# A change to a kernel

A Trainium2 kernel in raw Bass. Each change is traced through the code before it is run; then its result is given, and at the end why.

## The inputs

From the reference program:

~~~python
D_MODEL = 1024
BATCH = 1
SEQ = 128
DEPTH = 2
DEC_BATCH = 1
DEC_SEQ = 1024
PAST_LEN = 128
GRID_W = 64
MLA_HEADS = 6
MLA_Q_RANK = 384
MLA_KV_RANK = 256
MLA_NOPE_DIM = 64
MLA_ROPE_DIM = 32
MLA_V_DIM = 64
MLA_QK_DIM = MLA_NOPE_DIM + MLA_ROPE_DIM
MLA_WIDTH = MLA_HEADS * MLA_V_DIM
FNET_GROUPS = 4
FNET_GROUP_DIM = 64
FNET_WIDTH = FNET_GROUPS * FNET_GROUP_DIM
GQA_HEADS = 6
GQA_KV_HEADS = 2
GQA_HEAD_DIM = 64
GQA_GROUP = GQA_HEADS // GQA_KV_HEADS
GQA_WIDTH = GQA_HEADS * GQA_HEAD_DIM
MIX_WIDTH = MLA_WIDTH + FNET_WIDTH + GQA_WIDTH
IN_SIZES = (MLA_Q_RANK, MLA_KV_RANK, MLA_ROPE_DIM, FNET_WIDTH,
            GQA_WIDTH, GQA_KV_HEADS * GQA_HEAD_DIM, GQA_KV_HEADS * GQA_HEAD_DIM)
IN_WIDTH = sum(IN_SIZES)
D_FF = -(-8 * D_MODEL // (3 * 256)) * 256
ROPE_THETA = 10000.0
EPS = 1e-6
Q_BLOCK = 128
kernel_name = "hybrid_mla_fnet_gqa_diffusion_step"
~~~

The reference program's inputs, by name, type and shape:

~~~text
x_prompt: float32 [1, 128, 1024]
x_sample: float32 [1, 1024, 1024]
cache_mla_ckv: float32 [1, 2, 128, 256]
cache_mla_krope: float32 [1, 2, 128, 32]
cache_gqa_k: float32 [1, 2, 128, 2, 64]
cache_gqa_v: float32 [1, 2, 128, 2, 64]
c: float32 [1, 1024]
c_ctx: float32 [1024]
w_ada: float32 [2, 1024, 6144]
b_ada: float32 [2, 6144]
g_norm1: float32 [2, 1024]
g_norm2: float32 [2, 1024]
w_in: float32 [2, 1024, 1568]
g_q_a: float32 [2, 384]
w_q_up: float32 [2, 384, 576]
g_kv_a: float32 [2, 256]
w_kv_up: float32 [2, 256, 768]
g_q_head: float32 [2, 64]
g_k_head: float32 [2, 64]
w_out: float32 [2, 1024, 1024]
w_ffn_gate: float32 [2, 1024, 2816]
w_ffn_up: float32 [2, 1024, 2816]
w_ffn_down: float32 [2, 2816, 1024]
g_final: float32 [1024]
~~~

## The kernel

This version passes the check below. Parts that the changes do not touch are left out, as marked.

~~~python
from contextlib import ExitStack
import numpy as np
import concourse.bass as bass
from concourse import mybir
F32 = mybir.dt.float32
F32R = mybir.dt.float32r
ALU = mybir.AluOpType
ACT = mybir.ActivationFunctionType
AX_X = mybir.AxisListType.X
P = 128
D_MODEL, DEPTH, EPS = 1024, 2, 1e-6
CTX, LAT, PAST = 128, 1024, 128
T = CTX + LAT
KEYS = CTX + PAST + LAT
KT = KEYS // P
DK = D_MODEL // P
G, GW = 3, T // 3
# ... lines 18 to 20 left out
CHUNKS = D_FF // (2 * P)
MLA_SCALE = (NOPE + ROPE) ** -0.5
# ... lines 23 to 29 stand in the diff
N_IN, N_DFT, N_QUP, N_KVUP, N_OUT, N_FFN = len(IN_TILES), 2 * (LAT // P), 3, 2, DK, 6 * CHUNKS
U_DFT = N_IN
U_QUP = U_DFT + N_DFT
U_KVUP = U_QUP + N_QUP
U_OUT = U_KVUP + N_KVUP
U_FFN = U_OUT + N_OUT
UNITS = U_FFN + N_FFN
RING, STAGES = 6, 3
# ... lines 38 to 46 left out
E_V = E_QUP + 5 * G
E_K = E_V + KT
KGW, KG = KEYS // 4, 4
# ... lines 50 to 58 left out
R_USES = []
# ... lines 60 to 70 left out
    total, after = [0] * slots, []
# ... lines 72 to 80 left out
TILES, GROUPS = 18, 10
LAST_OF_GROUP = [9 * h + e for h in range(2) for e in (1, 3, 5, 7, 8)]
PAIRS = HEADS
PREP_AT = (3, 5, 7)
T_CHUNKS = [(0, 3), (3, 4), (7, 2)]
V_ORDER = [0] + list(range(2, KT)) + [1]
# ... lines 87 to 98 stand in the diff
    ctx = ExitStack()
    with ctx:
# ... lines 101 to 105 left out
        at = [0]
        def place(name, shape, dt, offset):
            return nc.alloc_sbuf_tensor_at(name, shape, dt, offset=base + offset)
        def keep(name, shape, dt=F32):
            size = int(np.prod(shape[1:])) * 4
            size += -size % 32
            at[0] += size
            return place(name, shape, dt, at[0] - size)
        x = keep("x", [P, DK, T])
# ... lines 115 to 120 stand in the diff
        rs = keep("rs", [P, 3, GW])
        nt = keep("nt", [P, 3, GW])
        probs = place("probs", [P, 2, T], F32, rs_at)
        act_lo = place("act_lo", [P, 2, T], F32R, rs_at)
        ident = keep("ident", [P, P])
        ones = keep("ones", [P, P])
        head_ones = keep("head_ones", [P, P])
# ... lines 128 to 133 stand in the diff
        chan_hi = keep("chan_hi", [P, 256], F32R)
        chan_lo = keep("chan_lo", [P, 256], F32R)
        cseq_hi = keep("cseq_hi", [P, 2, P], F32R)
        cseq_lo = keep("cseq_lo", [P, 2, P], F32R)
        eps_t = keep("eps_t", [P, 8])
        neg_max = keep("neg_max", [P, TILES])
        exp_sum = keep("exp_sum", [P, TILES])
        exp_inv = keep("exp_inv", [P, TILES])
        ph = at[0]
        def phase(first, *tensors):
            got, off = [], ph + first
            for name, shape, dt in tensors:
                got.append(place(name, shape, dt, off))
                off += int(np.prod(shape[1:])) * 4
            assert off <= room, (tensors[-1][0], off - room)
            return got
# ... lines 150 to 153 left out
        ev_q, u_raw, u_hi, u_lo, a_hi, a_lo, r_raw, r_out = phase(
            0, ("ev_q", [P, EV_SLOTS, GW], F32), ("u_raw", [P, 2, T], F32), ("u_hi", [P, 2, T], F32R),
            ("u_lo", [P, 2, T], F32R), ("a_hi", [P, 9, 512], F32R), ("a_lo", [P, 9, 512], F32R),
            ("r_raw", [P, 2, 4, GW], F32), ("r_out", [P, RO_SLOTS, GW], F32))
        cache_t = place("cache_t", [P, 2, P], F32, rs_at + 3 * GW * 4)
        cq_raw, cq_hi, cq_lo, ckv_hi, ckv_lo, nat_out = phase(
# ... lines 160 to 176 stand in the diff
            return nc.dram_tensor(name, shape, F32, kind="Internal").ap()
        s_in = dram("s_in", (SCR_ROWS, T))
# ... lines 179 to 189 left out
        def sem(name):
            return ctx.enter_context(nc.semaphore(name))
# ... lines 192 to 197 left out
        lay_ready, sq_used = sem("lay_ready"), sem("sq_used")
# ... lines 199 to 210 left out
        gv_copied = sem("gv_copied")
        tr_mm, tr_ev = sem("tr_mm"), sem("tr_ev")
        q_loaded, k_loaded, v_loaded = sem("q_loaded"), sem("k_loaded"), sem("v_loaded")
        prep_hi, prep_q, prep_k, prep_v = sem("prep_hi"), sem("prep_q"), sem("prep_k"), sem("prep_v")
# ... lines 215 to 221 stand in the diff
        gate_mm, up_mm, silu_done, act_f, act_h, act_done = (
            sem("gate_mm"), sem("up_mm"), sem("silu_done"), sem("act_f"), sem("act_h"), sem("act_done"))
        down_mm, down_add = sem("down_mm"), sem("down_add")
        pre_loaded, pre_const, pre_ident, pre_tr, pre_vec, pre_silu, pre_tab = (
            sem("pre_loaded"), sem("pre_const"), sem("pre_ident"), sem("pre_tr"), sem("pre_vec"), sem("pre_silu"),
            sem("pre_tab"))
# ... lines 228 to 233 stand in the diff
        w_in_v = a["w_in"].rearrange("l (k p) n -> l p k n", p=P)
        w_q_up_v = a["w_q_up"].rearrange("l (k p) (h n) -> l k p h n", p=P, h=HEADS)
        w_kv_up_v = a["w_kv_up"].rearrange("l (k p) (h c n) -> l k c p h n", p=P, h=HEADS, c=2)
        w_out_v = a["w_out"].rearrange("l (k p) n -> l p k n", p=P)
# ... lines 238 to 243 stand in the diff
            return slice(g * GW, (g + 1) * GW)
# ... lines 245 to 251 left out
        def s_place(s):
            return ps_flat[:, 1536 * (s % 2):1536 * (s % 2) + T]
        def t_place(r, c):
            return [(3 * ((r + 1) % 2) + 2, P), (6, 0), (7, 256)][c]
# ... lines 256 to 269 left out
        def settle(eng):
            eng.sem_inc(settled[eng], 1)
        @block.sync
        def _(sp):
# ... lines 274 to 290 left out
            sp.dma_start(tab_in[:, 0:256], a["t_chan"]).then_inc(pre_loaded, 16)
            sp.dma_start(tab_in[:, 256:512], a["t_ctx"]).then_inc(pre_loaded, 16)
            for i in range(9):
                if i >= 2:
# ... lines 295 to 306 stand in the diff
                    sp.wait_ge(unit_split, l * UNITS + u + 1)
                    settle(sp)
                    dst = w_in_st[:, s, c0:c1 or unit_width(u)]
                    if dst_shape:
                        dst = dst.rearrange("p (k n) -> p k n", n=dst_shape)
# ... lines 312 to 394 left out
                sp.dma_start(cache_in[:, 288:416], a["cache_gqa_k"][0, l].rearrange("t h d -> t (h d)"))\
# ... lines 396 to 402 stand in the diff
                    .then_inc(cache_stored, 16)
                sp.dma_start(s_kr[:, CTX:CTX + PAST], cache_t[0:ROPE, 0, :]).then_inc(cache_stored, 16)
# ... lines 405 to 440 left out
                def store_o(p, pi, g):
                    sp.wait_ge(o_done, pi * GROUPS + g + 1)
                    settle(sp)
                    row = p if g < 5 else 10 + p
# ... lines 445 to 460 stand in the diff
                pair(5, 1, last=True)
                sp.wait_ge(o_stored, (l + 1) * PAIRS * GROUPS * 16)
                for i in range(G * DK):
                    g, k = divmod(i, DK)
# ... lines 465 to 471 stand in the diff
                        s = (U_FFN + j) % STAGES
                        sp.wait_ge(unit_split, l * UNITS + c * 6 + U_FFN + j + 1)
                        if j < 4:
                            src = (w_gate_v, w_up_v)[j % 2][l, c, j // 2]
                            dst = w_in_st[:, s, :].rearrange("p (k n) -> p k n", n=P)
                        else:
                            src = w_down_v[l, c, j - 4]
                            dst = w_in_st[:, s, :].rearrange("p (k n) -> p k n", n=512)
# ... lines 480 to 491 left out
        def _(pool):
# ... lines 493 to 496 left out
            with pool.Fori(0, DEPTH) as l:
# ... lines 498 to 508 left out
                def split_unit(u):
                    s, st, w = u % RING, u % STAGES, unit_width(u)
                    pool.wait_ge(unit_loaded[st], l * (STAGE_LOADS[st] * 16) + loads_through(u) * 16)
                    wait_slot_used(u - RING)
                    if U_DFT <= u < U_QUP:
                        pool.wait_ge(dft_hi, l * N_DFT + u - U_DFT + 1)
                    else:
                        n = l * (UNITS - N_DFT) + (u if u < U_DFT else u - N_DFT)
                        settle(pool)
                        pool.tensor_copy(w_hi[:, s, 0:w], w_in_st[:, st, 0:w]).then_inc(unit_hi, 1)
                        pool.wait_ge(unit_hi, n + 1)
                    pool.tensor_tensor(w_lo[:, s, 0:w], w_in_st[:, st, 0:w], w_hi[:, s, 0:w].bitcast(F32),
                                       ALU.subtract).then_inc(unit_split, 1)
# ... lines 522 to 530 left out
                            .then_inc(nx_mul, 1)
# ... lines 532 to 538 stand in the diff
                        pool.wait_ge(prep_hi, y * 3 + 1)
                        if mla:
                            ins = pool.tensor_tensor(mq_lo[0:96, :], qst[0:96, :], mq_hi[0:96, :].bitcast(F32),
                                                     ALU.subtract)
                        else:
                            pool.wait_ge(p_done, tiles_done)
                            ins = pool.tensor_tensor(gq2[64:P, :], qst[64:P, :], gq2[64:P, :].bitcast(F32),
# ... lines 546 to 561 left out
                def pair(p, last=False):
                    pi = l * PAIRS + p
                    steps = [low_steps(False, pi * 2 + 1), () if last else low_steps(True, pi * 2 + 2)]
                    for s in range(TILES):
                        pool.wait_ge(inv_done, pi * TILES + s + 1)
                        settle(pool)
                        n = P if is_ctx(s) else T
                        pool.tensor_scalar(probs[:, s % 2, 0:n], probs[:, s % 2, 0:n], exp_inv[:, s:s + 1], 1.0,
# ... lines 570 to 581 stand in the diff
                    split_unit(u)
                with pool.Fori(1, CHUNKS) as c:
# ... lines 584 to 605 left out
        def _(act):
# ... lines 607 to 636 left out
            with act.Fori(0, DEPTH) as l:
# ... lines 638 to 754 left out
                for e in range(E_V, EVJ):
                    evacuate(e, ev_q, e % 4, P, GW if e < E_K else KGW)
                    store_ev(e, ev_q)
                    if e == E_V + 6:
                        for r in range(R_NORMED, R_NORMED + 3):
# ... lines 760 to 796 stand in the diff
                    for j in range(6):
# ... lines 798 to 815 left out
        def _(dve):
# ... lines 817 to 835 left out
            for i in range(9):
                dve.wait_ge(x_tr, 2 * i + 2)
# ... lines 838 to 853 stand in the diff
                dve.wait_ge(stat_y0, stat + 1)
# ... lines 855 to 869 left out
            with dve.Fori(0, DEPTH) as l:
                steps = [0]
                def link(ins):
# ... lines 873 to 879 stand in the diff
                nc.vector.tensor_copy(lvec[:, 9:17], vecs[:, 16:32].rearrange("p (l k) -> p l k", l=DEPTH)[:, l])
                link(nc.vector.tensor_copy(lvec[:, 17:25],
# ... lines 882 to 893 stand in the diff
# ... lines 894 to 912 left out
                def r_job(r):
# ... lines 914 to 921 left out
                    for n, (r_, i, k) in enumerate(R_USES):
# ... lines 923 to 928 left out
                        if kind in ("cq", "ckv"):
# ... lines 930 to 932 left out
                            if kind == "ckv":
# ... lines 934 to 937 left out
                                for c0, c1, k0 in key_pieces(g):
                                    k1 = k0 + c1 - c0
                                    ins = nc.vector.tensor_tensor(ckv_lo[:, i, k0:k1], out[:, c0:c1],
# ... lines 941 to 993 left out
                for i, (c0, w) in enumerate(((0, P), (P, P), (256, ROPE), (288, P))):
# ... lines 995 to 997 left out
# ... lines 998 to 1004 stand in the diff
                    def q_high():
                        dve.wait_ge(q_loaded, (y + 1) * 32)
                        dve.wait_ge(s_mm, tiles_done)
# ... lines 1008 to 1011 left out
                    def v_high():
                        dve.wait_ge(v_loaded, (y + 1) * 16)
                        dve.wait_ge(pv_mm, groups_done)
                        nc.vector.tensor_copy(v2[:, :, 0:VD], vst[:, :, :]).then_inc(prep_hi, 1)
# ... lines 1016 to 1044 stand in the diff
                                dve.wait_ge(pt_hi_done, pi * PAIR_CHUNKS + chunk_no(r, c) + 1)
                                nc.vector.tensor_tensor(
                                    pt_lo[:, b, k0:k0 + n, q0:q0 + P],
# ... lines 1048 to 1056 stand in the diff
                    nc.vector.tensor_copy(h_hi[:, k, cols(g)], wk[:, i % 4, :]).then_inc(mix_hi, 1)
# ... lines 1058 to 1060 left out
                def add_gated(m, g, gate, bank, done):
                    for c, c0, c1 in halves(g):
                        ins = nc.vector.scalar_tensor_tensor(
# ... lines 1064 to 1100 left out
        def _(pe):
            def mm3(out, wh, wl, xh, xl, first, last):
                nc.tensor.matmul(out, wh, xh, start=first, stop=False)
                nc.tensor.matmul(out, wh, xl, start=False, stop=False)
                return nc.tensor.matmul(out, wl, xh, start=False, stop=last)
# ... lines 1106 to 1110 left out
            for i in range(9):
                pe.wait_ge(x_loaded[i % 2], (i // 2 + 1) * 16)
                for half in range(2):
                    pe.wait_ge((x_ev_act, x_ev_dve)[half], i)
                    for j in range(4):
                        k = 4 * half + j
                        ins = nc.tensor.transpose(ps[:, half, j * P:(j + 1) * P], x_in[:, i % 2, k * P:(k + 1) * P],
# ... lines 1118 to 1135 stand in the diff
                    pe.wait_ge(sq_done, n0 + i + 1)
                    nc.tensor.matmul(ps[:, 5 + g, 0:GW], ones[:, :], wk[:, i % 4, :], start=(k == 0),
                                     stop=(k == DK - 1)).then_inc(sq_used, 1)
            with pe.Fori(0, DEPTH) as l:
# ... lines 1140 to 1250 left out
                for i, w in enumerate((P, P, ROPE, P)):
                    pe.wait_ge(tr_ev, l * 8 + 3 + i)
                    settle(pe)
                    nc.tensor.transpose(ps[:, 6 + i % 2, 0:w], ctx_in[0:w, i, :], ident[0:w, 0:w]).then_inc(tr_mm, 1)
# ... lines 1255 to 1322 stand in the diff
                    for g in range(G):
# ... lines 1324 to 1426 left out
    for name, shape in _OUTS:
# ... lines 1428 to 1431 left out
~~~

## The check

Each version is built for the chip and then run in the instruction-level simulator with its race detector on. The run must end, and the outputs must be finite and agree with the reference within bounds. A version can fail by a data race, a semaphore race, a deadlock, NaN or inf, wrong values, a read of memory that it has not written, or a refusal by the build. The simulator fills memory that was never written with NaN and refuses most reads of bytes that still belong to an earlier tile.

## Change 1, to the kernel above

~~~diff
--- before.py
+++ after.py
@@ -23,7 +23,7 @@
 GQA_SCALE = VD ** -0.5
 GRID_W = 64
 PRE_LOADS = 22
-DVE_STEPS = 49
+DVE_STEPS = 51
 IN_TILES = [("u", 672, 128), ("u", 800, 128), ("cq", 0, 128), ("cq", 128, 128), ("cq", 256, 128),
             ("ckv", 384, 128), ("ckv", 512, 128), ("kr", 640, 32), ("gk", 1312, 128), ("gv", 1440, 128),
             ("gq", 928, 128), ("gq", 1056, 128), ("gq", 1184, 128)]
@@ -87,12 +87,26 @@
 def is_ctx(s):
     return s % 9 == 8
 def chunk_no(s, c=0):
+    if s < 0:
+        return chunk_no(s + TILES, c) - PAIR_CHUNKS
     return 25 * (s // 9) + 3 * (s % 9) + c
 def chunks_of(s):
     return [(0, 0, 1)] if is_ctx(s) else [(c, k0, n) for c, (k0, n) in enumerate(T_CHUNKS)]
 def chunks_through(s):
     return chunk_no(s) + len(chunks_of(s))
 PAIR_CHUNKS = 50
+def products_at(s, first, last):
+    if s - 4 in LAST_OF_GROUP:
+        return LAST_OF_GROUP.index(s - 4)
+    if not first and s + TILES - 4 in LAST_OF_GROUP:
+        return LAST_OF_GROUP.index(s + TILES - 4) - GROUPS
+    return None
+def steps_of(last):
+    return range(2, TILES + (4 if last else 2))
+ADA_FIRST = 16
+ADA_OWN = [8, 6, 6, 6, 6]
+ADA_NEXT = [0, 4, 4, 4, 4]
+assert ADA_FIRST + sum(ADA_OWN) == 48 and sum(ADA_NEXT) == ADA_FIRST
 def group_of(s):
     return 5 * (s // 9) + (s % 9) // 2
 def build(nc, a, o):
@@ -115,6 +129,7 @@
         w_hi = keep("w_hi", [P, RING, 1024], F32R)
         w_lo = keep("w_lo", [P, RING, 1024], F32R)
         w_in_st = keep("w_stage", [P, STAGES, 1024])
+        ada_buf = place("ada_buf", [P, 2 * RING, DK, P], F32, at[0] - (2 * RING + STAGES) * 4096)
         wk = keep("wk", [P, 4, GW])
         kst = place("kst", [P, KEYS], F32, at[0] - 4 * GW * 4)
         rs_at = at[0]
@@ -128,6 +143,7 @@
         mod = keep("mod", [P, DEPTH * 48, 2])
         vecs = keep("vecs", [P, 80])
         lmod = keep("lmod", [P, 48, 2])
+        b_ada_t = keep("b_ada_t", [P, 96])
         lvec = keep("lvec", [P, 32])
         gs = keep("gs", [P, 2, DK, 2])
         silu_c = keep("silu_c", [P, 2, DK])
@@ -160,17 +176,16 @@
             EVB, ("cq_raw", [P, 3, T], F32), ("cq_hi", [P, 3, T], F32R), ("cq_lo", [P, 3, T], F32R),
             ("ckv_hi", [P, 2, KEYS], F32R), ("ckv_lo", [P, 2, KEYS], F32R), ("nat_out", [P, 416], F32))
         cache_in, ctx_in = phase(EVB, ("cache_in", [P, 416], F32), ("ctx_in", [P, 4, P], F32))
-        qst, vst, mq_hi, mq_lo, mk_hi, mk_lo, mv, gq2, gk2, gk_lo, gv2, pt_hi, pt_lo, o_bot, o_sum = phase(
+        qst, vst, mq_hi, mq_lo, mk_hi, mk_lo, mv, gq2, gk2, gk_lo, gv2, pt_hi, pt_lo, o_both, o_sum = phase(
             0, ("qst", [P, T], F32), ("vst", [P, KT, VD], F32), ("mq_hi", [P, T], F32R), ("mq_lo", [P, T], F32R),
             ("mk_hi", [P, KEYS], F32R), ("mk_lo", [P, KEYS], F32R), ("mv", [P, KT, P], F32R),
             ("gq2", [P, T], F32R), ("gk2", [P, KEYS], F32R), ("gk_lo", [P, KEYS], F32R), ("gv2", [P, KT, P], F32R),
             ("pt_hi", [P, 2, 9, 256], F32R), ("pt_lo", [P, 2, 9, 256], F32R),
-            ("o_bot", [P, 256], F32), ("o_sum", [P, 256], F32))
+            ("o_both", [P, 256], F32), ("o_sum", [P, 256], F32))
         ADA_SLOTS = 4
-        ada_w, vec_rows, ada_rows, c_in, tab_in, x_in = phase(
+        ada_w, vec_rows, ada_rows, tab_in, x_in = phase(
             0, ("ada_w", [P, ADA_SLOTS, DK, 512], F32), ("vec_rows", [80, P], F32), ("ada_rows", [96, P], F32),
-            ("b_ada_t", [P, 96], F32), ("tab_in", [P, 512], F32), ("x_in", [P, 2, D_MODEL], F32))
-        b_ada_t = c_in
+            ("tab_in", [P, 512], F32), ("x_in", [P, 2, D_MODEL], F32))
         y_out, = phase(0, ("y_out", [P, 2, D_MODEL], F32))
         ps = ctx.enter_context(nc.psum_tensor("ps", [P, 8, 512], F32))
         def dram(name, shape):
@@ -215,7 +230,7 @@
         s_mm, max_done, exp_done, inv_done, p_done = (
             sem("s_mm"), sem("max_done"), sem("exp_done"), sem("inv_done"), sem("p_done"))
         t_mm, pt_hi_done, pt_lo_done = sem("t_mm"), sem("pt_hi_done"), sem("pt_lo_done")
-        pv_mm, bot_done, o_done, o_stored = sem("pv_mm"), sem("bot_done"), sem("o_done"), sem("o_stored")
+        pv_mm, both_done, o_done, o_stored = sem("pv_mm"), sem("both_done"), sem("o_done"), sem("o_stored")
         mix_loaded = [sem(f"mix_loaded{i}") for i in range(4)]
         mix_hi, mix_split = sem("mix_hi"), sem("mix_split")
         out_mm, out_add = sem("out_mm"), sem("out_add")
@@ -228,6 +243,7 @@
         x_loaded = [sem(f"x_loaded{i}") for i in range(2)]
         x_tr, x_ev_act, x_ev_dve = sem("x_tr"), sem("x_ev_act"), sem("x_ev_dve")
         ada_loaded = [sem(f"ada_loaded{i}") for i in range(ADA_SLOTS)]
+        late_loaded, late_mm, late_ev = sem("late_loaded"), sem("late_mm"), sem("late_ev")
         ada_mm, ada_ev = sem("ada_mm"), sem("ada_ev")
         y_mod, y_tr, y_ev_act, y_ev_dve = sem("y_mod"), sem("y_tr"), sem("y_ev_act"), sem("y_ev_dve")
         y_stored = [sem(f"y_stored{i}") for i in range(2)]
@@ -238,6 +254,7 @@
         w_gate_v = a["w_ffn_gate"].rearrange("l (k p) (c t n) -> l c t p k n", p=P, t=2, n=P)
         w_up_v = a["w_ffn_up"].rearrange("l (k p) (c t n) -> l c t p k n", p=P, t=2, n=P)
         w_down_v = a["w_ffn_down"].rearrange("l (c k p) (h n) -> l c h p k n", k=2, p=P, h=2)
+        w_ada_u = a["w_ada"].rearrange("l (k p) (u n) -> l u p k n", p=P, n=P)
         w_ada_v = a["w_ada"].rearrange("l (k p) (q n) -> l q p k n", p=P, n=512)
         mix_v = s_mix.rearrange("h r t -> (h r) t")
         def cols(g):
@@ -295,12 +312,8 @@
                     sp.wait_ge(x_tr, 2 * (i - 1))
                 src = a["x_prompt"][0] if i == 0 else a["x_sample"][0, (i - 1) * P:i * P, :]
                 sp.dma_start(x_in[:, i % 2, :], src).then_inc(x_loaded[i % 2], 16)
-            for l in range(DEPTH):
-                for q in range(12):
-                    n = 12 * l + q
-                    if n >= ADA_SLOTS:
-                        sp.wait_ge(ada_mm, n - ADA_SLOTS + 1)
-                    sp.dma_start(ada_w[:, n % ADA_SLOTS, :, :], w_ada_v[l, q]).then_inc(ada_loaded[n % ADA_SLOTS], 16)
+            for q in range(ADA_FIRST // 4):
+                sp.dma_start(ada_w[:, q, :, :], w_ada_v[0, q]).then_inc(ada_loaded[q], 16)
             with sp.Fori(0, DEPTH) as l:
                 def load_unit(u, src, dst_shape=None, c0=0, c1=None):
                     s = u % STAGES
@@ -396,7 +409,7 @@
                     .then_inc(cache_loaded, 16)
                 for r in range(R_NORMED, len(R_JOBS)):
                     load_r(r)
-                for m in range(4):
+                for m in range(STAGES):
                     load_unit(U_OUT + m, w_out_v[l, :, :, m * P:(m + 1) * P], P)
                 sp.wait_ge(tr_ev, l * 8 + 4)
                 sp.dma_start(s_gk[:, :, CTX:CTX + PAST].rearrange("h r t -> (h r) t"), cache_t[:, 1, :])\
@@ -445,16 +458,32 @@
                     c0, n = (0, CTX) if g % 5 == 4 else (CTX + 256 * (g % 5), 256)
                     sp.dma_start(s_mix[row, :, c0:c0 + n], o_sum[0:64, 0:n]).then_inc(o_stored, 16)
                 load_mla(0, l * 12)
-                def pair(p, kv, last=False):
+                def load_ada(p, windows, own, own0, nxt):
+                    sp.wait_ge(late_mm, l * 5 + windows)
+                    settle(sp)
+                    for j in range(own):
+                        sp.dma_start(ada_buf[:, j, :, :], w_ada_u[l, own0 + j]).then_inc(late_loaded, 16)
+                    for j in range(nxt):
+                        sp.dma_start(ada_buf[:, own + j, :, :], w_ada_u[DEPTH - 1, (p - 1) * nxt + j])\
+                            .then_inc(late_loaded, 16)
+                def pair(p, kv, first=False, last=False):
                     pi = l * PAIRS + p
                     load_gqa(p, kv, pi * 2 + 1)
+                    if first:
+                        load_ada(p, 0, 8, ADA_FIRST, 0)
+                    else:
+                        for g in range(GROUPS - 2, GROUPS):
+                            store_o(p - 1, pi - 1, g)
+                        if not last:
+                            load_ada(p, p, 6, ADA_FIRST + 8 + (p - 1) * 6, 4)
                     for g in range(3):
                         store_o(p, pi, g)
                     if not last:
                         load_mla(p + 1, pi * 2 + 2)
-                    for g in range(3, GROUPS):
+                    for g in range(3, GROUPS if last else GROUPS - 2):
                         store_o(p, pi, g)
-                with sp.Fori(0, 3) as p:
+                pair(0, 0, first=True)
+                with sp.Fori(1, 3) as p:
                     pair(p, 0)
                 with sp.Fori(3, 5) as p:
                     pair(p, 1)
@@ -465,7 +494,7 @@
                     if i >= 4:
                         sp.wait_ge(mix_split, l * G * DK + i - 3)
                     sp.dma_start(wk[:, i % 4, :], mix_v[k * P:(k + 1) * P, cols(g)]).then_inc(mix_loaded[i % 4], 16)
-                for m in range(4, N_OUT):
+                for m in range(STAGES, N_OUT):
                     load_unit(U_OUT + m, w_out_v[l, :, :, m * P:(m + 1) * P], P)
                 with sp.Fori(0, CHUNKS) as c:
                     for j in range(6):
@@ -532,7 +561,7 @@
                 for u in range(4):
                     split_unit(u)
                 norm_mul(l * (2 * G * DK), l * STATS)
-                for u in range(4, U_OUT + 4):
+                for u in range(4, U_OUT):
                     split_unit(u)
                 def low_steps(mla, y):
                     def q_low(tiles_done=0):
@@ -570,12 +599,17 @@
                                            ALU.mult, ALU.mult).then_inc(p_done, 1)
                         if s % 9 in PREP_AT and steps[s // 9]:
                             steps[s // 9][PREP_AT.index(s % 9)](pi * TILES + s + 1)
+                        elif last and s % 9 in PREP_AT:
+                            if s == 9 + PREP_AT[0]:
+                                pool.wait_ge(late_mm, (l + 1) * 5)
+                                settle(pool)
+                            split_unit(U_OUT + PREP_AT.index(s % 9))
                 with pool.Fori(0, 3) as p:
                     pair(p)
                 with pool.Fori(3, 5) as p:
                     pair(p)
                 pair(5, last=True)
-                for u in range(U_OUT + 4, U_FFN + 4):
+                for u in range(U_OUT + STAGES, U_FFN + 4):
                     split_unit(u)
                 norm_mul(l * (2 * G * DK) + G * DK, l * STATS + STATS - G)
                 for u in range(U_FFN + 4, U_FFN + 6):
@@ -760,37 +794,48 @@
                             r_store(r)
                 for r in range(R_NORMED + 3, len(R_JOBS)):
                     r_store(r)
-                def pair(p):
+                def exp_tile(pi, s):
+                    act.wait_ge(max_done, pi * TILES + s + 1)
+                    if s >= 2:
+                        act.wait_ge(t_mm, pi * PAIR_CHUNKS + chunks_through(s - 2))
+                    n = P if is_ctx(s) else T
+                    nc.scalar.activation(probs[:, s % 2, 0:n], s_place(s)[:, 0:n], ACT.Exp,
+                                         bias=neg_max[:, s % TILES:s % TILES + 1],
+                                         accum_out=exp_sum[:, s % TILES:s % TILES + 1]).then_inc(exp_done, 1)
+                def pair(p, first=False, last=False):
                     pi = l * PAIRS + p
-                    for s in range(TILES + 3):
+                    if first:
+                        for s in range(2):
+                            exp_tile(pi, s)
+                    for s in steps_of(last):
                         r = s - 2
-                        if s - 3 in LAST_OF_GROUP:
-                            g = LAST_OF_GROUP.index(s - 3)
-                            n = CTX if g % 5 == 4 else 256
-                            act.wait_ge(pv_mm, pi * GROUPS + g + 1)
-                            act.wait_ge(o_done, pi * GROUPS + g)
-                            nc.scalar.activation(o_bot[0:64, 0:n], ps[64:P, 7, 0:n], ACT.Copy).then_inc(bot_done, 1)
-                        if 0 <= r < TILES:
+                        if r < TILES:
                             b, q0 = group_of(r) % 2, P * ((r % 9) % 2)
                             for c, k0, n in chunks_of(r):
                                 bank, col = t_place(r, c)
                                 act.wait_ge(t_mm, pi * PAIR_CHUNKS + chunk_no(r, c) + 1)
-                                if group_of(r) >= 2 and c == 0 and q0 == 0:
+                                if c == 0 and q0 == 0 and (group_of(r) >= 2 or not first):
                                     act.wait_ge(pv_mm, pi * GROUPS + group_of(r) - 1)
                                 nc.scalar.activation(pt_hi[:, b, k0:k0 + n, q0:q0 + P],
                                                      ps[:, bank, col:col + n * P].rearrange("p (k t) -> p k t", t=P),
                                                      ACT.Copy).then_inc(pt_hi_done, 1)
-                        if s < TILES:
-                            act.wait_ge(max_done, pi * TILES + s + 1)
-                            if s >= 2:
-                                act.wait_ge(t_mm, pi * PAIR_CHUNKS + chunks_through(s - 2))
-                            n = P if is_ctx(s) else T
-                            nc.scalar.activation(probs[:, s % 2, 0:n], s_place(s)[:, 0:n], ACT.Exp,
-                                                 bias=neg_max[:, s:s + 1], accum_out=exp_sum[:, s:s + 1])\
-                                .then_inc(exp_done, 1)
-                with act.Fori(0, 5) as p:
+                                if c == 0:
+                                    out_both(pi, s, first, last)
+                        else:
+                            out_both(pi, s, first, last)
+                        if s < TILES or not last:
+                            exp_tile(pi, s)
+                def out_both(pi, s, first, last):
+                    g = products_at(s, first, last)
+                    if g is not None:
+                        n = CTX if g % 5 == 4 else 256
+                        act.wait_ge(pv_mm, pi * GROUPS + g + 1)
+                        act.wait_ge(o_done, pi * GROUPS + g)
+                        nc.scalar.activation(o_both[:, 0:n], ps[:, 7, 0:n], ACT.Copy).then_inc(both_done, 1)
+                pair(0, first=True)
+                with act.Fori(1, 5) as p:
                     pair(p)
-                pair(5)
+                pair(5, last=True)
                 act.wait_ge(out_add, (l + 1) * G * DK)
                 norm_x(l * STATS + STATS - G, l * (2 * G * DK) + G * DK, 1)
                 with act.Fori(0, CHUNKS) as c:
@@ -838,16 +883,14 @@
                 nc.vector.tensor_copy(x[:, 4:8, i * P:(i + 1) * P], ps[:, 1, :].rearrange("p (k t) -> p k t", k=4))\
                     .then_inc(x_ev_dve, 1)
             dve.wait_ge(pre_vec, 2)
-            mod_v = mod[:, :, :].rearrange("p (i s n) c -> p i s n c", s=ADA_SLOTS, n=4)
-            b_v = b_ada_t[:, :].rearrange("p (i s n) -> p i s n", s=ADA_SLOTS, n=4)
-            with dve.Fori(0, 24 // ADA_SLOTS) as i:
-                for s in range(ADA_SLOTS):
-                    dve.wait_ge(ada_mm, i * ADA_SLOTS + s + 1)
-                    got = ps[:, 2 + s % 2, 0:8].rearrange("p (n c) -> p n c", c=2)
-                    for c in range(2):
-                        ins = nc.vector.tensor_tensor(mod_v[:, i, s, :, c], got[:, :, c], b_v[:, i, s, :], ALU.add)
-                    ins.then_inc(ada_ev, 1)
-            dve.wait_ge(ada_ev, 24)
+            for q in range(ADA_FIRST // 4):
+                dve.wait_ge(ada_mm, q + 1)
+                got = ps[:, 2 + q % 2, 0:8].rearrange("p (n c) -> p n c", c=2)
+                for c in range(2):
+                    ins = nc.vector.tensor_tensor(mod[:, 4 * q:4 * q + 4, c], got[:, :, c], b_ada_t[:, 4 * q:4 * q + 4],
+                                                  ALU.add)
+                ins.then_inc(ada_ev, 1)
+            dve.wait_ge(ada_ev, ADA_FIRST // 4)
             dve.wait_ge(x_ev_act, 9)
             dve.wait_ge(x_ev_dve, 9)
             def newton(stat, slot):
@@ -873,7 +916,9 @@
                     steps[0] += 1
                     ins.then_inc(dve_step, 1)
                     dve.wait_ge(dve_step, l * DVE_STEPS + steps[0])
-                nc.vector.tensor_copy(lmod[:, :, :], mod[:, :, :].rearrange("p (l n) c -> p l n c", l=DEPTH)[:, l])
+                mod_l = mod[:, :, :].rearrange("p (l n) c -> p l n c", l=DEPTH)
+                b_l = b_ada_t[:, :].rearrange("p (l n) -> p l n", l=DEPTH)
+                nc.vector.tensor_copy(lmod[:, 0:ADA_FIRST, :], mod_l[:, l, 0:ADA_FIRST])
                 nc.vector.tensor_copy(lvec[:, 0:3], vecs[:, 56:62].rearrange("p (l k) -> p l k", l=DEPTH)[:, l])
                 nc.vector.tensor_copy(lvec[:, 3:5], vecs[:, 62:66].rearrange("p (l k) -> p l k", l=DEPTH)[:, l])
                 nc.vector.tensor_copy(lvec[:, 5:9], vecs[:, 66:74].rearrange("p (v l) -> p l v", l=DEPTH)[:, l])
@@ -882,12 +927,13 @@
                                            vecs[:, 32:48].rearrange("p (l k) -> p l k", l=DEPTH)[:, l]))
                 q_gains = lvec[:, 5:9].rearrange("p (a b) -> p a b", b=2)[:, :, 0]
                 nc.vector.tensor_scalar(q_gains, q_gains, GQA_SCALE, None, ALU.mult)
-                for which in range(2):
+                def gain_and_scale(which):
                     for c in range(2):
                         ins = nc.vector.scalar_tensor_tensor(
                             out=gs[:, which, :, c], in0=lmod[:, 24 * which + 8:24 * which + 16, c], scalar=1.0,
                             in1=lvec[:, 9 + 8 * which:17 + 8 * which], op0=ALU.add, op1=ALU.mult)
-                ins.then_inc(lay_ready, 1)
+                    return ins
+                gain_and_scale(0).then_inc(lay_ready, 1)
                 for g in range(G):
                     newton(l * STATS + g, g)
                 split_norm(l * (2 * G * DK))
@@ -998,7 +1044,8 @@
                     nc.vector.tensor_copy(nat_out[:, c0:c0 + w], ps[:, 6 + i % 2, 0:w]).then_inc(tr_ev, 1)
                 def inverse(pi, s):
                     dve.wait_ge(exp_done, pi * TILES + s + 1)
-                    nc.vector.reciprocal(exp_inv[:, s:s + 1], exp_sum[:, s:s + 1]).then_inc(inv_done, 1)
+                    i = s % TILES
+                    nc.vector.reciprocal(exp_inv[:, i:i + 1], exp_sum[:, i:i + 1]).then_inc(inv_done, 1)
                 def high_steps(mla, tiles_done, groups_done, y):
                     rows = 96 if mla else P
                     qh, kh, v2 = (mq_hi, mk_hi, mv) if mla else (gq2, gk2, gv2)
@@ -1016,29 +1063,43 @@
                     return q_high, k_high, v_high
                 for step in high_steps(True, l * PAIRS * TILES, l * PAIRS * GROUPS, l * 12):
                     step()
-                def pair(p, last=False):
+                def max_tile(pi, s):
+                    dve.wait_ge(s_mm, pi * TILES + s + 1)
+                    n = P if is_ctx(s) else T
+                    nc.vector.tensor_reduce(neg_max[:, s % TILES:s % TILES + 1], s_place(s)[:, 0:n], AX_X, ALU.max,
+                                            negate=True).then_inc(max_done, 1)
+                def out_sum(pi, s, first, last):
+                    g = products_at(s, first, last)
+                    if g is not None:
+                        n = CTX if g % 5 == 4 else 256
+                        dve.wait_ge(both_done, pi * GROUPS + g + 1)
+                        dve.wait_ge(o_stored, (pi * GROUPS + g) * 16)
+                        nc.vector.tensor_tensor(o_sum[0:64, 0:n], o_both[0:64, 0:n], o_both[64:P, 0:n], ALU.add)\
+                            .then_inc(o_done, 1)
+                def add_bias(dst, u0, bias):
+                    n = bias.shape[-1]
+                    got = ps[:, 6, 2 * u0:2 * (u0 + n)].rearrange("p (n c) -> p n c", c=2)
+                    for c in range(2):
+                        ins = nc.vector.tensor_tensor(dst[:, :, c], got[:, :, c], bias, ALU.add)
+                    return ins
+                def pair(p, first=False, last=False):
                     pi = l * PAIRS + p
                     steps = [high_steps(False, pi * TILES, pi * GROUPS, pi * 2 + 1),
                              () if last else high_steps(True, pi * TILES + 9, pi * GROUPS + 5, pi * 2 + 2)]
-                    for s in range(TILES + 3):
+                    if first:
+                        for s in range(2):
+                            max_tile(pi, s)
+                            if s:
+                                inverse(pi, 0)
+                    for s in steps_of(last):
                         r = s - 2
                         if s < TILES and s % 9 + 1 in PREP_AT and steps[s // 9]:
                             steps[s // 9][PREP_AT.index(s % 9 + 1)]()
-                        if s < TILES:
-                            dve.wait_ge(s_mm, pi * TILES + s + 1)
-                            n = P if is_ctx(s) else T
-                            nc.vector.tensor_reduce(neg_max[:, s:s + 1], s_place(s)[:, 0:n], AX_X, ALU.max,
-                                                    negate=True).then_inc(max_done, 1)
-                        if 1 <= s <= TILES:
+                        if s < TILES or not last:
+                            max_tile(pi, s)
+                        if s <= TILES or not last:
                             inverse(pi, s - 1)
-                        if s - 3 in LAST_OF_GROUP:
-                            g = LAST_OF_GROUP.index(s - 3)
-                            n = CTX if g % 5 == 4 else 256
-                            dve.wait_ge(bot_done, pi * GROUPS + g + 1)
-                            dve.wait_ge(o_stored, (pi * GROUPS + g) * 16)
-                            nc.vector.tensor_tensor(o_sum[0:64, 0:n], ps[0:64, 7, 0:n], o_bot[0:64, 0:n], ALU.add)\
-                                .then_inc(o_done, 1)
-                        if 0 <= r < TILES:
+                        if r < TILES:
                             b, q0 = group_of(r) % 2, P * ((r % 9) % 2)
                             for c, k0, n in chunks_of(r):
                                 bank, col = t_place(r, c)
@@ -1048,9 +1109,28 @@
                                     ps[:, bank, col:col + n * P].rearrange("p (k t) -> p k t", t=P),
                                     pt_hi[:, b, k0:k0 + n, q0:q0 + P].bitcast(F32), ALU.subtract)\
                                     .then_inc(pt_lo_done, 1)
-                with dve.Fori(0, 5) as p:
+                        out_sum(pi, s, first, last)
+                    if not last:
+                        dve.wait_ge(late_mm, l * 5 + p + 1)
+                        if first:
+                            add_bias(mod_l[:, l, ADA_FIRST:24], 0, b_l[:, l, ADA_FIRST:24]).then_inc(late_ev, 1)
+                        else:
+                            own = mod[:, :, :].rearrange("p (l g n) c -> p l g n c", l=DEPTH, n=6)
+                            own_b = b_ada_t[:, :].rearrange("p (l g n) -> p l g n", l=DEPTH, n=6)
+                            nxt = mod[:, 48 * (DEPTH - 1):48 * (DEPTH - 1) + ADA_FIRST, :]\
+                                .rearrange("p (g n) c -> p g n c", n=4)
+                            nxt_b = b_ada_t[:, 48 * (DEPTH - 1):48 * (DEPTH - 1) + ADA_FIRST]\
+                                .rearrange("p (g n) -> p g n", n=4)
+                            add_bias(own[:, l, p + 3], 0, own_b[:, l, p + 3])
+                            add_bias(nxt[:, p - 1], 6, nxt_b[:, p - 1]).then_inc(late_ev, 1)
+                pair(0, first=True)
+                with dve.Fori(1, 5) as p:
                     pair(p)
                 pair(5, last=True)
+                dve.wait_ge(late_ev, (l + 1) * 5)
+                nc.vector.memset(eps_t[:, 5:6], 0.0)
+                link(nc.vector.tensor_copy(lmod[:, ADA_FIRST:48, :], mod_l[:, l, ADA_FIRST:48]))
+                link(gain_and_scale(1))
                 for i in range(G * DK):
                     g, k = divmod(i, DK)
                     dve.wait_ge(mix_loaded[i % 4], l * (G * DK // 4 * 16) + (i // 4 + 1) * 16)
@@ -1118,18 +1198,15 @@
                                                   ident[:, :])
                     ins.then_inc(x_tr, 1)
             pe.wait_ge(pre_silu, 1)
-            with pe.Fori(0, 24 // ADA_SLOTS) as i:
-                for s in range(ADA_SLOTS):
-                    pe.wait_ge(ada_loaded[s], i * 16 + 16)
-                    if s >= 2:
-                        pe.wait_ge(ada_ev, i * ADA_SLOTS + s - 1)
-                    else:
-                        pe.wait_ge(ada_ev, i * ADA_SLOTS)
-                    for j in range(4):
-                        for k in range(DK):
-                            ins = nc.tensor.matmul(ps[:, 2 + s % 2, 2 * j:2 * j + 2], ada_w[:, s, k, j * P:(j + 1) * P],
-                                                   silu_c[:, :, k], start=(k == 0), stop=(k == DK - 1))
-                    ins.then_inc(ada_mm, 1)
+            for q in range(ADA_FIRST // 4):
+                pe.wait_ge(ada_loaded[q], 16)
+                if q >= 2:
+                    pe.wait_ge(ada_ev, q - 1)
+                for j in range(4):
+                    for k in range(DK):
+                        ins = nc.tensor.matmul(ps[:, 2 + q % 2, 2 * j:2 * j + 2], ada_w[:, q, k, j * P:(j + 1) * P],
+                                               silu_c[:, :, k], start=(k == 0), stop=(k == DK - 1))
+                ins.then_inc(ada_mm, 1)
             def sum_squares(n0):
                 for i in range(G * DK):
                     g, k = divmod(i, DK)
@@ -1255,68 +1332,86 @@
                 pe.wait_ge(ev_done, (l + 1) * EVJ)
                 pe.wait_ge(tr_ev, (l + 1) * 8)
                 settle(pe)
-                def pair(p):
+                def scores(pi, s, first):
+                    mla, t = s % TILES < 9, s % 9
+                    if t == 0:
+                        pe.wait_ge(prep_q, pi * 2 + s // 9 + 1)
+                        pe.wait_ge(prep_k, pi * 2 + s // 9 + 1)
+                    if s >= 2:
+                        pe.wait_ge(exp_done, pi * TILES + s - 1)
+                    q0 = 0 if is_ctx(s) else CTX + t * P
+                    qs = slice(q0, q0 + P)
+                    parts = [(0, P, 0)] if is_ctx(s) else [(0, 512, CTX), (512, 512, CTX + 512),
+                                                           (1024, P, CTX + 1024)]
+                    for c0, n, k0 in parts:
+                        if c0 == 1024 and s >= 3 - (not first):
+                            pe.wait_ge(pt_lo_done, pi * PAIR_CHUNKS + chunk_no(s - 3) + 1)
+                        out, ks = s_place(s)[:, c0:c0 + n], slice(k0, k0 + n)
+                        if mla:
+                            ins = mm3(out, mq_hi[0:96, qs], mq_lo[0:96, qs], mk_hi[0:96, ks], mk_lo[0:96, ks],
+                                      True, True)
+                        else:
+                            nc.tensor.matmul(out, gq2[:, qs], gk2[:, ks], start=True, stop=False)
+                            ins = nc.tensor.matmul(out, gq2[0:64, qs], gk_lo[0:64, ks], start=False, stop=True)
+                    ins.then_inc(s_mm, 1)
+                def products(pi, g, s):
+                    if g % 5 == 0:
+                        pe.wait_ge(prep_v, pi * 2 + 1 + g // 5)
+                    pe.wait_ge(pt_lo_done, pi * PAIR_CHUNKS + chunks_through(min(s - 3, TILES - 1)))
+                    pe.wait_ge(both_done, pi * GROUPS + g)
+                    v2 = mv if g % GROUPS < 5 else gv2
+                    n, tiles_, kt0 = (CTX, 1, 0) if g % 5 == 4 else (256, 9, 1)
+                    for kt in range(tiles_):
+                        for part, pt in enumerate((pt_hi, pt_lo)):
+                            ins = nc.tensor.matmul(ps[:, 7, 0:n], v2[:, kt0 + kt, :], pt[:, g % 2, kt, 0:n],
+                                                   start=(kt == 0 and part == 0),
+                                                   stop=(kt == tiles_ - 1 and part == 1))
+                    ins.then_inc(pv_mm, 1)
+                def pair(p, first=False, last=False):
                     pi = l * PAIRS + p
-                    for s in range(TILES + 3):
-                        mla = s < 9
-                        if s < TILES:
-                            t = s % 9
-                            if t == 0:
-                                y = pi * 2 + (0 if mla else 1)
-                                pe.wait_ge(prep_q, y + 1)
-                                pe.wait_ge(prep_k, y + 1)
-                            if s >= 2:
-                                pe.wait_ge(exp_done, pi * TILES + s - 1)
-                            q0 = 0 if is_ctx(s) else CTX + t * P
-                            qs = slice(q0, q0 + P)
-                            parts = [(0, P, 0)] if is_ctx(s) else [(0, 512, CTX), (512, 512, CTX + 512),
-                                                                   (1024, P, CTX + 1024)]
-                            for c0, n, k0 in parts:
-                                if c0 == 1024 and s >= 3:
-                                    pe.wait_ge(pt_lo_done, pi * PAIR_CHUNKS + chunk_no(s - 3) + 1)
-                                out, ks = s_place(s)[:, c0:c0 + n], slice(k0, k0 + n)
-                                if mla:
-                                    ins = mm3(out, mq_hi[0:96, qs], mq_lo[0:96, qs], mk_hi[0:96, ks], mk_lo[0:96, ks],
-                                              True, True)
-                                else:
-                                    nc.tensor.matmul(out, gq2[:, qs], gk2[:, ks], start=True, stop=False)
-                                    ins = nc.tensor.matmul(out, gq2[0:64, qs], gk_lo[0:64, ks], start=False, stop=True)
-                            ins.then_inc(s_mm, 1)
-                        if s - 3 in LAST_OF_GROUP:
-                            g = LAST_OF_GROUP.index(s - 3)
-                            if g % 5 == 0:
-                                pe.wait_ge(prep_v, pi * 2 + (1 if g < 5 else 2))
-                            pe.wait_ge(pt_lo_done, pi * PAIR_CHUNKS + chunks_through(s - 3))
-                            pe.wait_ge(o_done, pi * GROUPS + g)
-                            if 0 <= s - 3 < TILES - 0 and s - 3 + 1 < TILES and s >= 3:
-                                pe.wait_ge(pt_lo_done, pi * PAIR_CHUNKS + chunks_through(s - 3))
-                            v2 = mv if g < 5 else gv2
-                            n, tiles_, kt0 = (CTX, 1, 0) if g % 5 == 4 else (256, 9, 1)
-                            for kt in range(tiles_):
-                                for part, pt in enumerate((pt_hi, pt_lo)):
-                                    ins = nc.tensor.matmul(ps[:, 7, 0:n], v2[:, kt0 + kt, :], pt[:, g % 2, kt, 0:n],
-                                                           start=(kt == 0 and part == 0),
-                                                           stop=(kt == tiles_ - 1 and part == 1))
-                            ins.then_inc(pv_mm, 1)
+                    if first:
+                        for s in range(2):
+                            scores(pi, s, first)
+                    for s in steps_of(last):
+                        if s < TILES or not last:
+                            scores(pi, s, first)
+                        g = products_at(s, first, last)
                         r = s - 2
-                        if 0 <= r < TILES:
-                            pe.wait_ge(p_done, pi * TILES + r + 1)
-                            for c, k0, n in chunks_of(r):
-                                bank, col = t_place(r, c)
-                                if c == 0 and s - 1 < TILES:
-                                    pe.wait_ge(exp_done, pi * TILES + s)
-                                if c == 1 and r >= 1:
-                                    pe.wait_ge(pt_lo_done, pi * PAIR_CHUNKS + chunks_through(r - 1))
-                                if c == 2 and s - 3 in LAST_OF_GROUP:
-                                    pe.wait_ge(o_done, pi * GROUPS + LAST_OF_GROUP.index(s - 3) + 1)
-                                for j in range(n):
-                                    kt = k0 + j
-                                    ins = nc.tensor.transpose(ps[:, bank, col + j * P:col + (j + 1) * P],
-                                                              probs[:, r % 2, kt * P:(kt + 1) * P], ident[:, :])
-                                ins.then_inc(t_mm, 1)
-                with pe.Fori(0, 5) as p:
+                        if r >= TILES:
+                            if g is not None:
+                                products(pi, g, s)
+                            continue
+                        pe.wait_ge(p_done, pi * TILES + r + 1)
+                        for c, k0, n in chunks_of(r):
+                            bank, col = t_place(r, c)
+                            if c == 0 and (s - 1 < TILES or not last):
+                                pe.wait_ge(exp_done, pi * TILES + s)
+                            if c == 1 and (r >= 1 or not first):
+                                pe.wait_ge(pt_lo_done, pi * PAIR_CHUNKS + chunks_through(r - 1))
+                            if c == 1 and r == 0 and not first:
+                                pe.wait_ge(late_ev, l * 5 + p)
+                            if c == 2 and g is not None:
+                                pe.wait_ge(both_done, pi * GROUPS + g + 1)
+                            for j in range(n):
+                                kt = k0 + j
+                                ins = nc.tensor.transpose(ps[:, bank, col + j * P:col + (j + 1) * P],
+                                                          probs[:, r % 2, kt * P:(kt + 1) * P], ident[:, :])
+                            ins.then_inc(t_mm, 1)
+                            if c == 0 and g is not None:
+                                products(pi, g, s)
+                    if not last:
+                        units = 8 if first else 10
+                        pe.wait_ge(late_loaded, l * (48 * 16) + (8 * 16 if first else p * (10 * 16) + 8 * 16))
+                        pe.wait_ge(pt_lo_done, pi * PAIR_CHUNKS + chunks_through(TILES - 2))
+                        for j in range(units):
+                            for k in range(DK):
+                                ins = nc.tensor.matmul(ps[:, 6, 2 * j:2 * j + 2], ada_buf[:, j, k, :], silu_c[:, :, k],
+                                                       start=(k == 0), stop=(k == DK - 1))
+                        ins.then_inc(late_mm, 1)
+                pair(0, first=True)
+                with pe.Fori(1, 5) as p:
                     pair(p)
-                pair(5)
+                pair(5, last=True)
                 for u in range(U_OUT, U_FFN):
                     m = u - U_OUT
                     wh, wl = unit(u, P)
~~~

### Trace

1. The hunks, in order.
- `DVE_STEPS` goes from 49 to 51.
- `chunk_no` takes negative s; `products_at`, `steps_of` and the ADA constants are new.
- `ada_buf` [P, 12, 8, 128] is placed over the weight ring.
- `b_ada_t` becomes a kept tensor.
- `o_bot` becomes `o_both`; `c_in` leaves the phase.
- `bot_done` becomes `both_done`; `late_loaded`, `late_mm`, `late_ev` and the view `w_ada_u` are new.
- SP: 4 early ada loads instead of 24; 3 early `w_out` loads; `load_ada`; stores of groups 8 and 9 move to the next pair.
- Pool: three `U_OUT` splits move into the last pair.
- ACT: `exp_tile` runs across pairs; `out_both` copies `ps[:, 7, 0:n]` to `o_both`.
- DVE: 4 early bias adds; `lmod` is copied in two parts; `gain_and_scale`; `inverse` modulo 18; `out_sum`; `add_bias` from bank 6; two new `link` calls.
- PE: 4 early ada groups; `scores`, `products`; late ada matmuls into bank 6.

2. Operands of `out_sum`. The old line was `tensor_tensor(o_sum[0:64, 0:n], ps[0:64, 7, 0:n], o_bot[0:64, 0:n], ALU.add)`: one PSUM input, one SBUF input, both from partition 0. The new line is `tensor_tensor(o_sum[0:64, 0:n], o_both[0:64, 0:n], o_both[64:P, 0:n], ALU.add)`. `o_both` comes from `phase`, which calls `alloc_sbuf_tensor_at`, so both inputs are SBUF, starting at partitions 0 and 64. Is that legal on VectorE? The Trainium skill, in "VectorE: DVE Perf Modes", states that the compiler back end compares the start partitions of the SBUF inputs of `tensor_tensor` and refuses the instruction with NCC_IBIR297 when they differ; the exception for a PSUM pointer scalar covers other instructions. It also warns that such an instruction can hang together with a later Vector instruction. Is the line emitted? `products_at(5, True, False)` gives 0 because 1 is in `LAST_OF_GROUP`, so pair 0 emits it at s = 5. The instruction is illegal as written.

3. Other new operands. `out_both` is an ACT copy from PSUM to SBUF on all 128 partitions. `add_bias` has one PSUM input and one SBUF input, writing SBUF. The late matmuls are fp32 with two output columns. All three are legal.

4. `ada_buf` placement. `w_hi`, `w_lo` and `w_stage` take 24576, 24576 and 12288 bytes, 61440 in all, which is 15 × 4096, so the offset is the start of `w_hi`. Its size is 12 × 8 × 128 × 4 = 49152, exactly `w_hi` plus `w_lo`; at most 10 slots are used. The stage is untouched, so the three early `w_out` loads survive. Is the first overwrite ordered after PE's last ring read? `load_ada(p, 0, ...)` waits `late_mm >= l*5`, which is 0 in layer 0; any ordering comes from earlier waits of SP, whose lines are left out. In the other direction, Pool waits `late_mm >= (l+1)*5` at s = 12 before the splits at s = 12, 14, 16 write the ring; s = 3, 5, 7 take the first branch because `steps[0]` is not empty.

5. Ada counts. Loads per layer are 8 + 4 × 10 = 48, matching `l * (48 * 16)`. PE waits 128, 288, 448, 608, 768 for p = 0 to 4. Batch p is issued only after `late_mm >= l*5 + p`, so each threshold equals everything issued so far and no other increments can meet it. Own units start at 16, 24, 30, 36, 42; DVE writes group p + 3 of 6, that is 24, 30, 36, 42. Next-layer units (p − 1) × 4 cover 0 to 15 of layer 1, written in layer 0 before layer 1 copies them. The indices agree.

6. Bank 6. The late matmuls wait `pt_lo_done >= chunks_through(16)` = 46 + 3 = 49, which covers chunk 1 of tile 16, the last tile that uses bank 6 (tile 17 has only chunk 0). DVE waits `late_mm` before reading. The next transposes into bank 6, at c = 1, r = 0, wait `late_ev >= l*5 + p`, pair 5 included. Each `start=True` group ends before the next begins. That wait closes the bank.

7. Group schedule. Groups 0 to 7 fall on s = 5, 7, 9, 11, 12, 14, 16, 18. Groups 8 and 9 fall on s = 2, 3 of the next pair as g = −2, −1, or on s = 20, 21 in pair 5. For g = −2: g % 5 = 3, g % 2 = 0, g % 10 = 8, so `gv2`, n = 256, buffer 0. For g = −1: g % 5 = 4, n = 128, buffer 1. `chunks_through(-1)` = 49 − 50 + 1 = 0, the whole previous pair. Each pair contributes ten increments in order.

8. Bank 7 and `o_both`. `products` waits `pt_lo_done` through tile s − 3, so the reads of columns 256 onward are over, and `both_done >= pi*10 + g` for the previous copy. The c = 2 transposes wait `both_done >= pi*10 + g + 1`, replacing the removed `o_done` waits, since DVE no longer reads products in PSUM. ACT waits `pv_mm` before the copy and `o_done >= pi*10 + g` before overwriting `o_both`. These accesses are ordered.

9. Cycle check on `pt_hi`. At s = 2 of a later pair, ACT waits `pv_mm >= pi*10 − 1`, the product of group 8. PE issues it right after the c = 0 transposes, needing `pt_lo_done >= pi*50` and `both_done >= pi*10 − 2`, both from the previous pair. At s = 11, r = 9, ACT needs 4 products; group 3 follows c = 0 likewise. At s = 13 it needs 5; group 4 went at s = 12. PE's c = 2 needs `out_both`, which ACT issues after its c = 0 copy. No cycle forms here.

10. Stores. `out_sum` for g = −2 waits for stores through group 7, issued in the earlier SP pair; g = −1 waits for group 8, issued after `load_gqa`, whose waits are left out. Each store needs `o_done`, which needs the previous store complete, so one is in flight at a time.

11. Scores across pairs. At s = 18, `mla` is true and the waits are `pi*2 + 3`, met by the prep steps for `y = pi*2 + 2`. At s = 2 of a later pair the third part waits `chunk_no(-1) + 1` = 0, covering tile 17's chunk in bank 2, which place 0 spans.

12. Step count and late copy. Two `link` calls are added and 49 + 2 = 51. The `lmod[16:48]` copy follows `late_ev >= (l+1)*5`, and `gain_and_scale(1)` follows its link. The fourth early `w_out` load is deferred in step with the deferred split, and Pool resumes at `U_OUT + 3`. Space grows by 384 bytes of kept memory.

13. Weighing. The counts, banks and indices in steps 4 to 12 close, with two orderings resting on lines left out. Step 2 holds on every schedule and is met at the build, before any instruction runs: two SBUF inputs starting at partitions 0 and 64. The possible ring overwrite race and the Vector hang rank below it. The forecast is a refusal by the build.

Verdict before the run: the build refuses it (chance of passing: 8 in 100).

### Result

The version failed with a data race.

~~~text
RaceCondition: Serialization hazard (Vector (DVE) instruction with SBUF inputs in different quadrants then Vector (DVE) read through the second SBUF read interface): the earlier instruction is DVE instruction #357 and engine DVE is only synchronized with DVE instructions through #351 when the current instruction issues; the earlier instruction's two SBUF tensor inputs start in different quadrants (groups of 32 partitions), the current one has two SBUF tensor inputs or may run in a two-port perf mode (trn2: and reads a quadrant of the earlier one's second input), and the engine does not wait until it is empty before any instruction after the earlier one, the current one included: it can hang.
Earlier instruction:
I-7168 : DVE TensorTensor wait:S[o_stored]>=R[DVE_tmp_7165] out=[dt.float32@o_sum_113_set:[[256, 64], [1, 256]]] in=[dt.float32@o_both_112_set:[[256, 64], [1, 256]], dt.float32@o_both_112_set+16384:[[256, 64], [1, 256]]] op=AluOpType.add  update:S[o_done]++1
Current instruction:
I-7173 : DVE TensorCopy wait:S[pv_mm]>=R[DVE_tmp_7063] out=[dt.float32r@gv2_109_set:[[1280, 128], [128, 10], [1, 64]]] in=[dt.float32@vst_100_set:[[640, 128], [1, 640]]]  update:S[prep_hi]++1
~~~

## Trying a fix

Step 2 found the operand pair: DVE #357 is the add in `out_sum`, with `o_both` inputs at partitions 0 and 64. The run shows the hang hazard instead of a build refusal: `v_high`'s copy to `gv2` issues with DVE synchronised only through #351. A wait on the add's own `o_done` must intervene.

~~~diff
--- before.py
+++ after.py
@@ -1077,4 +1077,5 @@
                         nc.vector.tensor_tensor(o_sum[0:64, 0:n], o_both[0:64, 0:n], o_both[64:P, 0:n], ALU.add)\
                             .then_inc(o_done, 1)
+                        dve.wait_ge(o_done, pi * GROUPS + g + 1)
                 def add_bias(dst, u0, bias):
                     n = bias.shape[-1]
~~~

Each group raises `o_done` once and in order, so `pi * GROUPS + g + 1` is exactly the add's own completion, also for g = -2 and -1. Every later DVE instruction then starts with that add finished. The wait needs nothing beyond the add, so it brings no cycle, and it takes no SBUF. The remaining risk is a fault hidden until now, chiefly the `ada_buf` overwrite or the late bank 6 work. Chance of passing: 77 in 100.

The patched version passed the check.

The run confirms that the wait closes the reported hazard in the simulator; the patched version was not run on a chip. It cures the hang by the skill's model. "must intervene" is too strong: starting both inputs at one partition, in `out_both` and `out_sum`, would also do, and would remove the pair that step 2 says the compiler back end refuses.

## Why change 1 failed

By the Trainium skill, "VectorE: DVE Perf Modes", an add whose two SBUF inputs start in different quadrants can hang with a later Vector instruction that reads, through the second read interface, a quadrant of the add's second input, unless a wait, a DRAIN or a held instruction intervenes. Before the change the add had one PSUM input, so `v_high` was safe behind it. The program reached the simulator, so the build of this check did not refuse the add.

The trace in hindsight. Step 2 found the right line but stopped at "The instruction is illegal as written". Step 13 then claimed it "is met at the build, before any instruction runs". Both assumed that this check's build applies NCC_IBIR297; the program was built and simulated.

Step 2 noted that the add "can hang together with a later Vector instruction" but never looked for that instruction. The printed DVE loop ends s = 5 with `out_sum` and opens s = 6 with `steps[0][2]`, which is `v_high`: a 128-partition SBUF copy with no wait on `o_done`. That pair deserved more than the low rank step 13 gave it.

The numbers in steps 4 to 12 recount correctly. The ring overwrite suspected in step 4 was not reported: the patched version keeps `load_ada` unchanged and passed the race detector.

To carry over. When a change gives a Vector instruction two SBUF inputs that start in different quadrants, follow the Vector queue to every later instruction that has two SBUF inputs or may run in a two-port mode and reads a quadrant of the first one's second input, and check that a wait on the first, a DRAIN or a held instruction comes between. Do not count on the build to refuse it.
